# One streamed layer of stick-breaking attention, spatial gating and gated feed-forward

A Trainium2 kernel in Tile, and a series of changes to it. Each change is traced through the code, then its result is given.

The kernel holds the 256 prompt and 64 sample positions as 320 columns and streams every weight block from HBM over the SP queue. ScalarE and VectorE split weights and activations into F32R high and low halves, and in `block` TensorE adds three products per 128-deep chunk into one of three `acc` PSUM tiles. `block` advances a tick counter twice for each 2048-deep product, and `at` hangs the attention and spatial-gate steps on later ticks, so that they are issued between weight blocks. The pools give each tag a fixed number of SBUF or PSUM slots. The framework derives the semaphores from the recorded reads and writes, while `manual_schedule` and `keep_in_program_order` fix the order in chosen places.

## The reference

~~~python
import jax, jax.numpy as jnp
from jax import lax
import numpy as np
D_MODEL = 2048
BATCH = 1
SEQ = 256
DEPTH = 1
DEC_BATCH = 1
DEC_SEQ = 64
PAST_LEN = 256
CHUNK = 64
Q_BLOCK = 128
SB_HEAD_DIM = 128
SB_HEADS = D_MODEL // 256
SB_WIDTH = SB_HEADS * SB_HEAD_DIM
SGU_GROUP_DIM = 128
SGU_GROUPS = D_MODEL // 256
SGU_WIDTH = SGU_GROUPS * SGU_GROUP_DIM
SGU_LEN = 128
D_FF = -(-8 * D_MODEL // (3 * 256)) * 256
IN_COLS = 3 * SB_WIDTH + 2 * SGU_WIDTH + 2 * D_MODEL
EPS = 1e-6
kernel_name = "stickbreak_sgu_hybrid_stream_step"
def rmsnorm(x, g):
    x32 = x.astype(jnp.float32)
    y = x32 * lax.rsqrt(jnp.mean(x32 * x32, axis=-1, keepdims=True) + EPS)
    return (y * g.astype(jnp.float32)).astype(x.dtype)
def stick_breaking_block(q_blk, q_pos, k, v, k_pos):
    z = jnp.einsum('bqhd,bkhd->bhqk', q_blk.astype(jnp.float32), k.astype(jnp.float32)) * (SB_HEAD_DIM ** -0.5)
    mask = k_pos[None, :] < q_pos[:, None]
    log_beta = jax.nn.log_sigmoid(z)
    log_stay = jnp.where(mask, jax.nn.log_sigmoid(-z), 0.0)
    log_rest = lax.cumsum(log_stay, axis=3, reverse=True) - log_stay
    w = jnp.where(mask, jnp.exp(log_beta + log_rest), 0.0)
    o = jnp.einsum('bhqk,bkhd->bqhd', w, v.astype(jnp.float32))
    return o.astype(q_blk.dtype)
def stick_breaking_prompt(q, k, v):
    B, S = q.shape[0], q.shape[1]
    nb = S // Q_BLOCK
    pos = jnp.arange(S)
    qb = q.reshape(B, nb, Q_BLOCK, SB_HEADS, SB_HEAD_DIM).transpose(1, 0, 2, 3, 4)
    pb = pos.reshape(nb, Q_BLOCK)
    out = lax.map(lambda a: stick_breaking_block(a[0], a[1], k, v, pos), (qb, pb))
    return out.transpose(1, 0, 2, 3, 4).reshape(B, S, SB_HEADS, SB_HEAD_DIM)
def stick_breaking_sample(q, k_new, v_new, cache_k_l, cache_v_l):
    past = cache_k_l.shape[1]
    t = q.shape[1]
    k = jnp.concatenate([cache_k_l, k_new], axis=1)
    v = jnp.concatenate([cache_v_l, v_new], axis=1)
    return stick_breaking_block(q, past + jnp.arange(t), k, v, jnp.arange(past + t))
def spatial_gate(u, vn, w_s, b_s):
    B, T = vn.shape[0], vn.shape[1]
    L = min(T, SGU_LEN)
    nb = T // L
    c = jnp.arange(L) // CHUNK
    mask = c[None, :] <= c[:, None]
    w = jnp.where(mask, w_s[:, :L, :L], 0.0)
    vg = vn.reshape(B, nb, L, SGU_GROUPS, SGU_GROUP_DIM)
    s = jnp.einsum('gts,bnsgc->bntgc', w, vg) + b_s[:, :L].T[None, None, :, :, None]
    return u * s.reshape(B, T, SGU_WIDTH)
def layer(x, l, cache_k, cache_v, norm_mix, w_in, b_gate, sgu_norm, w_spatial, b_spatial,
          w_branch_a, w_branch_b, w_out, norm_ffn, w_gate_up, w_down):
    B, T = x.shape[0], x.shape[1]
    xn = rmsnorm(x, norm_mix[l])
    proj = xn @ w_in[l]
    q, k, v, u, vs, g = jnp.split(proj, [SB_WIDTH, 2 * SB_WIDTH, 3 * SB_WIDTH,
                                         3 * SB_WIDTH + SGU_WIDTH, 3 * SB_WIDTH + 2 * SGU_WIDTH], axis=-1)
    q = q.reshape(B, T, SB_HEADS, SB_HEAD_DIM)
    k = k.reshape(B, T, SB_HEADS, SB_HEAD_DIM)
    v = v.reshape(B, T, SB_HEADS, SB_HEAD_DIM)
    if cache_k is None:
        a = stick_breaking_prompt(q, k, v)
    else:
        a = stick_breaking_sample(q, k, v, cache_k[l], cache_v[l])
    a = a.reshape(B, T, SB_WIDTH)
    u = jax.nn.gelu(u)
    vs = rmsnorm(jax.nn.gelu(vs), sgu_norm[l])
    bb = spatial_gate(u, vs, w_spatial[l], b_spatial[l])
    gates = jax.nn.sigmoid(g + b_gate[l])
    g_a, g_b = gates[..., :D_MODEL], gates[..., D_MODEL:]
    merged = g_a * (a @ w_branch_a[l]) + g_b * (bb @ w_branch_b[l])
    h = x + merged @ w_out[l]
    hn = rmsnorm(h, norm_ffn[l])
    gu = hn @ w_gate_up[l]
    h = h + (jax.nn.silu(gu[..., :D_FF]) * gu[..., D_FF:]) @ w_down[l]
    return h, k, v, vs
def trunk(x, cache_k, cache_v, norm_mix, w_in, b_gate, sgu_norm, w_spatial, b_spatial,
          w_branch_a, w_branch_b, w_out, norm_ffn, w_gate_up, w_down, norm_final):
    ks, vs_list, svs = [], [], []
    for l in range(DEPTH):
        x, k, v, sv = layer(x, l, cache_k, cache_v, norm_mix, w_in, b_gate, sgu_norm, w_spatial,
                            b_spatial, w_branch_a, w_branch_b, w_out, norm_ffn, w_gate_up, w_down)
        ks.append(k)
        vs_list.append(v)
        svs.append(sv)
    return rmsnorm(x, norm_final), jnp.stack(ks), jnp.stack(vs_list), jnp.stack(svs)
def setup_inputs(seed: int = 0) -> dict:
    key = jax.random.key(seed)
    ks = jax.random.split(key, 20)
    f32 = jnp.float32
    n = lambda k, shape, s: (jax.random.normal(k, shape, f32) * s)
    return {
        "x_prompt": n(ks[0], (BATCH, SEQ, D_MODEL), 1.0),
        "x_sample": n(ks[1], (DEC_BATCH, DEC_SEQ, D_MODEL), 1.0),
        "cache_k": n(ks[2], (DEPTH, DEC_BATCH, PAST_LEN, SB_HEADS, SB_HEAD_DIM), 1.0),
        "cache_v": n(ks[3], (DEPTH, DEC_BATCH, PAST_LEN, SB_HEADS, SB_HEAD_DIM), 1.0),
        "norm_mix": 1.0 + n(ks[4], (DEPTH, D_MODEL), 0.02),
        "w_in": n(ks[5], (DEPTH, D_MODEL, IN_COLS), D_MODEL ** -0.5),
        "b_gate": n(ks[6], (DEPTH, 2 * D_MODEL), 0.02),
        "sgu_norm": 1.0 + n(ks[7], (DEPTH, SGU_WIDTH), 0.02),
        "w_spatial": n(ks[8], (DEPTH, SGU_GROUPS, SGU_LEN, SGU_LEN), SGU_LEN ** -0.5),
        "b_spatial": 1.0 + n(ks[9], (DEPTH, SGU_GROUPS, SGU_LEN), 0.1),
        "w_branch_a": n(ks[10], (DEPTH, SB_WIDTH, D_MODEL), SB_WIDTH ** -0.5),
        "w_branch_b": n(ks[11], (DEPTH, SGU_WIDTH, D_MODEL), SGU_WIDTH ** -0.5),
        "w_out": n(ks[12], (DEPTH, D_MODEL, D_MODEL), D_MODEL ** -0.5),
        "norm_ffn": 1.0 + n(ks[13], (DEPTH, D_MODEL), 0.02),
        "w_gate_up": n(ks[14], (DEPTH, D_MODEL, 2 * D_FF), D_MODEL ** -0.5),
        "w_down": n(ks[15], (DEPTH, D_FF, D_MODEL), D_FF ** -0.5),
        "norm_final": 1.0 + n(ks[16], (D_MODEL,), 0.02),
    }
def reference(x_prompt, x_sample, cache_k, cache_v, norm_mix, w_in, b_gate, sgu_norm, w_spatial,
              b_spatial, w_branch_a, w_branch_b, w_out, norm_ffn, w_gate_up, w_down, norm_final):
    y_prompt, k_prompt, v_prompt, _ = trunk(
        x_prompt, None, None, norm_mix, w_in, b_gate, sgu_norm, w_spatial, b_spatial,
        w_branch_a, w_branch_b, w_out, norm_ffn, w_gate_up, w_down, norm_final)
    y_sample, k_sample, v_sample, sgu_v_sample = trunk(
        x_sample, cache_k, cache_v, norm_mix, w_in, b_gate, sgu_norm, w_spatial, b_spatial,
        w_branch_a, w_branch_b, w_out, norm_ffn, w_gate_up, w_down, norm_final)
    return (y_prompt, y_sample, k_prompt, v_prompt, k_sample, v_sample, sgu_v_sample)
_drawn_inputs = setup_inputs
def setup_inputs(seed=0):
    import zlib
    import numpy as np
    out = dict(_drawn_inputs(seed))
    spreads = {}
    factors = {'norm_mix': 2.743, 'b_gate': 8.0, 'sgu_norm': 2.84, 'norm_ffn': 4.174, 'norm_final': 2.903}
    for name, (base, spread) in spreads.items():
        noise = np.random.default_rng([zlib.crc32(name.encode()), seed]).standard_normal(out[name].shape)
        drawn = base * np.exp(spread * noise) if base else spread * noise
        out[name] = __import__('jax').numpy.asarray(drawn.astype(out[name].dtype))
    for name, factor in factors.items():
        out[name] = (out[name] * factor).astype(out[name].dtype)
    return out
~~~

## The kernel

This version passes the check below.

~~~python
from contextlib import ExitStack
import concourse.bass as bass
import concourse.tile as tile
from concourse import mybir
from concourse.masks import make_identity
from concourse._compat import with_exitstack
F32 = mybir.dt.float32
F32R = mybir.dt.float32r
AF = mybir.ActivationFunctionType
ALU = mybir.AluOpType
P = 128
TP = 256
TS = 64
T = TP + TS
D = 2048
KD = D // P
H = 8
HALF = 8
FF = 5632
KF = FF // P
SLICES = ((0, 16), (16, 16), (32, 12))
PAST = 256
EPS = 1e-6
NEG = -1.0e30
QSCALE = 128.0 ** -0.5
WARM = 10
START_BUFS = 8
@with_exitstack
def stream_step(ctx: ExitStack, tc: tile.TileContext, xT, w_in, w_a, w_b, w_out, w_gu, w_down,
                gains, ws_t, bs, ck_t, cv, y_t, k_t, v_t, sv_t):
    nc = tc.nc
    pool = lambda name, bufs=1, **kw: ctx.enter_context(tc.tile_pool(name=name, bufs=bufs, **kw))
    const = pool("const")
    wraw = pool("wraw", 3)
    wsplit = pool("wsplit", 4)
    big = pool("big")
    tmp = pool("tmp", 2)
    psum = pool("psum", space=bass.MemoryType.PSUM)
    def acc():
        return psum.tile([P, 512], F32, tag="acc", bufs=3, name="acc")
    def aux():
        return psum.tile([P, 512], F32, tag="aux", bufs=4, name="aux")
    def aux1():
        return psum.tile([P, 512], F32, tag="aux1", bufs=1, name="aux1")
    state = {"tick": 0}
    later: dict[int, list] = {}
    def at(tick, fn, *a):
        assert tick > state["tick"], (tick, state["tick"])
        later.setdefault(tick, []).append((fn, a))
    def tick():
        state["tick"] += 1
        for fn, a in later.pop(state["tick"], ()):
            fn(*a)
    def weights(src, n, view=lambda t: t):
        raw = wraw.tile([P, HALF * P], F32, tag="raw", name="raw")
        d = nc.sync.dma_start(out=view(raw[:, : n * P]), in_=src)
        if state["tick"] < 4:
            tc.keep_in_program_order(d)
        wh = wsplit.tile([P, HALF * P], F32R, tag="wh", name="wh")
        wl = wsplit.tile([P, HALF * P], F32R, tag="wl", name="wl")
        nc.scalar.copy(out=wh[:, : n * P], in_=raw[:, : n * P])
        nc.vector.tensor_tensor(out=wl[:, : n * P], in0=raw[:, : n * P],
                                in1=wh[:, : n * P].bitcast(F32), op=ALU.subtract)
        return wh, wl
    def product(ps, w, j, x, first, last):
        wh, wl = w
        a, b = wh[:, j * P : (j + 1) * P], wl[:, j * P : (j + 1) * P]
        nc.tensor.matmul(ps[:, :T], a, x[0], start=first, stop=False)
        nc.tensor.matmul(ps[:, :T], a, x[1], start=False, stop=False)
        nc.tensor.matmul(ps[:, :T], b, x[0], start=False, stop=last)
    def block(src, act):
        ps = acc()
        nk = len(act)
        for k0 in range(0, nk, HALF):
            n = min(HALF, nk - k0)
            w = weights(src[:, k0 * P : (k0 + n) * P], n)
            for j in range(n):
                product(ps, w, j, act[k0 + j], k0 + j == 0, k0 + j == nk - 1)
            tick()
        return ps[:, :T]
    def slot(tag):
        return big.tile([P, T], F32R, tag=tag, bufs=32, name=tag)
    def pair(name):
        return big.tile([P, 2 * T], F32, tag="D", bufs=8, name=name)
    def halves(n, name):
        out, both = [], []
        for i in range(n):
            if i % 2 == 0:
                t = pair(name)
                both.append(t)
            out.append(t[:, i % 2 * T : (i % 2 + 1) * T])
        return out, both
    def split(tag, src):
        hi, lo = slot(tag), slot(tag)
        nc.scalar.copy(out=hi, in_=src)
        nc.vector.tensor_tensor(out=lo, in0=src, in1=hi.bitcast(F32), op=ALU.subtract)
        return hi, lo
    def gained(tag, src, gain):
        hi, lo = slot(tag), slot(tag)
        nc.scalar.activation(out=hi, in_=src, func=AF.Copy, scale=gain)
        nc.vector.scalar_tensor_tensor(out=lo, in0=src, scalar=gain, in1=hi.bitcast(F32),
                                       op0=ALU.mult, op1=ALU.subtract)
        return hi, lo
    def t320(tag, bufs=2, dt=F32):
        return tmp.tile([P, T], dt, tag=tag, bufs=bufs, name=tag)
    const.tile([P, 32], F32, name="margin")
    ones = const.tile([P, P], F32, name="ones")
    tc.keep_in_program_order(nc.gpsimd.memset(ones, 1.0))
    gain = const.tile([P, 88], F32, name="gain")
    nc.scalar.dma_start(out=gain, in_=gains)
    g_mix, g_ffn, g_fin = gain[:, 0:16], gain[:, 16:32], gain[:, 32:48]
    g_sgu, b_gate = gain[:, 48:56], gain[:, 56:88]
    eps_t = const.tile([P, 1], F32, name="eps_t")
    nc.gpsimd.memset(eps_t, EPS)
    warm = const.tile([P, 1], F32, name="warm")
    nc.scalar.activation(out=warm, in_=eps_t, func=AF.Square)
    ident = const.tile([P, P], F32, name="ident")
    make_identity(nc, ident)
    def newton(r, ms, e):
        nc.vector.reciprocal(out=r, in_=r)
        nc.vector.scalar_tensor_tensor(out=e, in0=ms, scalar=-0.5, in1=r, op0=ALU.mult, op1=ALU.mult)
        nc.vector.tensor_tensor(out=e, in0=e, in1=r, op=ALU.mult)
        nc.vector.scalar_tensor_tensor(out=r, in0=e, scalar=1.5, in1=r, op0=ALU.add, op1=ALU.mult)
    def rms(name, totals, width):
        ps = aux1()
        for i, t in enumerate(totals):
            nc.tensor.matmul(ps[:, :T], ones.bitcast(F32R), t, start=i == 0, stop=i == len(totals) - 1)
        ms = t320("ev")
        nc.vector.tensor_scalar(out=ms, in0=ps[:, :T], scalar1=1.0 / width, scalar2=EPS,
                                op0=ALU.mult, op1=ALU.add)
        r = const.tile([P, T], F32, tag="rms", bufs=2, name=name)
        nc.scalar.activation(out=r, in_=ps[:, :T], func=AF.Sqrt, bias=eps_t, scale=1.0 / width)
        newton(r, ms, t320("bb"))
        return r
    def sum_halves(t):
        hi, lo = (const.tile([P, T], F32R, tag=n, name=n) for n in ("sumh", "suml"))
        nc.vector.tensor_copy(hi, t)
        nc.vector.tensor_tensor(out=lo, in0=t, in1=hi.bitcast(F32), op=ALU.subtract)
        return hi, lo
    class Squares:
        def __init__(self, name):
            self.total = const.tile([P, T], F32, tag="total", bufs=2, name=name)
            self.n = 0
        def add(self, src, engine=None):
            if self.n == 0:
                nc.scalar.activation(out=self.total, in_=src, func=AF.Square)
            else:
                sq = t320("sq", 1)
                nc.scalar.activation(out=sq, in_=src, func=AF.Square)
                (engine or nc.gpsimd).tensor_tensor(out=self.total, in0=self.total, in1=sq, op=ALU.add)
            self.n += 1
    w_qkv = w_in[0 : 3 * H].rearrange("(b h) p k -> b p h k", h=H)
    xs = []
    first = [[acc(), acc()], [aux(), aux()], [aux(), aux()]]
    totx = const.tile([P, T], F32, tag="total", bufs=2, name="totx")
    xp = [pair("x") for _ in range(KD // 2)]
    dummy = aux1()
    unit = nc.const_aps.tensor(1.0, [P, P], F32)
    for _ in range(WARM):
        nc.tensor.matmul(dummy[:, :P], unit, unit, start=True, stop=True)
    def load_x(c, n):
        nc.sync.dma_start(out=xp[c // 2].rearrange("p (c t) -> p c t", c=2)[:, c % 2 : c % 2 + n, :],
                          in_=xT[:, c : c + n, :])
    def load_w(b, c, n):
        raw = spool.tile([P, HALF * P], F32, tag="raw0", bufs=START_BUFS, name="raw0")
        nc.sync.dma_start(out=raw[:, : 2 * n * P].rearrange("p (h k) -> p h k", h=2),
                          in_=w_qkv[b, :, 0:2, c * P : (c + n) * P])
        return raw
    def split_w(raw, n, chunks=None):
        w = ws[-1] if chunks and chunks.start else tuple(
            wsplit.tile([P, HALF * P], F32R, tag=t, name=t) for t in ("wh", "wl"))
        r, h, l = (t[:, : 2 * n * P].rearrange("p (h k) -> p h k", h=2) for t in (raw, *w))
        if chunks:
            r, h, l = (t[:, :, chunks.start * P : chunks.stop * P] for t in (r, h, l))
        nc.scalar.copy(out=h, in_=r)
        nc.vector.tensor_tensor(out=l, in0=r, in1=h.bitcast(F32), op=ALU.subtract)
        return w
    def use_w(b, wh, wl, c, n):
        for w, parts, last in ((wh, (0, 1), False), (wl, (0,), True)):
            for j in range(n):
                for h in range(2):
                    for i in parts:
                        nc.tensor.matmul(first[b][h][:, :T], w[:, (h * n + j) * P : (h * n + j + 1) * P],
                                         xs[c + j][i], start=not last and c + j + i == 0,
                                         stop=last and c + j == KD - 1)
    def x_split(c, n):
        for m in range(c, c + n):
            xs.append(gained("A", xp[m // 2][:, m % 2 * T : (m % 2 + 1) * T], g_mix[:, m : m + 1]))
    def squares(c, n):
        for x in xp[c // 2 : (c + n) // 2]:
            if x is xp[0]:
                nc.scalar.activation(out=sqx, in_=x, func=AF.Square)
            else:
                s = spool.tile([P, 2 * T], F32, tag="xx", bufs=1, name="xx")
                nc.scalar.activation(out=s, in_=x, func=AF.Square)
                nc.vector.tensor_tensor(out=sqx, in0=sqx, in1=s, op=ALU.add)
    ENGINES = {mybir.EngineType.SP, mybir.EngineType.Activation, mybir.EngineType.DVE, mybir.EngineType.PE}
    got = {}
    STEPS = ((0, 2), (2, 2), (4, 4), (8, 4), (12, 4))
    with tc.tile_pool(name="start", bufs=1) as spool, tc.manual_schedule(engines=ENGINES):
        sqx = spool.tile([P, 2 * T], F32, name="sqx")
        load_x(0, 2)
        raws = {(0, 0): load_w(0, 0, 2)}
        for b, c in ((1, 0), (2, 0)):
            raws[b, c] = load_w(b, c, 2)
        for i, (c, n) in enumerate(STEPS[1:], 1):
            for m in range(c, c + n, 2):
                load_x(m, 2)
            if c == 8:
                load_x(12, 2)
                load_x(14, 2)
            for b in range(3):
                raws[b, c] = load_w(b, c, n)
            if c == 8:
                break
        for b in range(3):
            raws[b, 12] = load_w(b, 12, 4)
        for c, n in STEPS:
            ws = []
            if c == 0:
                x_split(0, 1)
                ws.append(split_w(raws[0, 0], n, slice(0, 1)))
                x_split(1, 1)
                split_w(raws[0, 0], n, slice(1, 2))
            else:
                x_split(c, n)
                ws.append(split_w(raws[0, c], n))
            if c == 12:
                squares(12, 4)
                nc.vector.tensor_tensor(out=totx, in0=sqx[:, :T], in1=sqx[:, T:], op=ALU.add)
                hx = sum_halves(totx)
            for b in (1, 2):
                ws.append(split_w(raws[b, c], n))
            for b in range(3):
                use_w(b, *ws[b], c, n)
                if c == 12 and b == 1:
                    got["rx"] = rms("rx", hx, D)
            if c in (2, 4, 8):
                squares(0 if c == 2 else c, 4)
    attn = {}
    att_ctx = ExitStack()
    apool = att_ctx.enter_context(tc.tile_pool(name="attn", bufs=1))
    wst = apool.tile([P, H, P], F32, name="wst")
    bsb = apool.tile([P, H, P], F32, name="bsb")
    wso = apool.tile([P, H // 2, P], F32, name="wso")
    nc.gpsimd.memset(wso, 0.0)
    def gate_load():
        tc.keep_in_program_order(nc.sync.dma_start(out=wst.rearrange("p g t -> p (g t)"), in_=ws_t))
        nc.gpsimd.memset(wst[64:128, :, 0:64], 0.0)
        by_pair = ws_t.rearrange("p (g j t) -> j p g t", j=2, t=P)
        for j in range(2):
            r = slice(j * TS, (j + 1) * TS)
            nc.gpsimd.dma_start(out=wso[r, :, r], in_=by_pair[j, 0:TS, :, 0:TS])
    def bias_load():
        tc.keep_in_program_order(
            nc.sync.dma_start(out=bsb.rearrange("p g t -> p (g t)"), in_=bs.to_broadcast([P, H * P])))
    Z, KT = 384, T + PAST
    mdiag = apool.tile([P, P], F32, name="mdiag")
    nc.gpsimd.memset(mdiag, 0.0)
    nc.gpsimd.affine_select(out=mdiag, in_=mdiag, pattern=[[-1, P]], base=0, channel_multiplier=1,
                            compare_op=ALU.is_gt, fill=NEG)
    mown = apool.tile([P, TS], F32, name="mown")
    wown = apool.tile([P, P], F32, name="wown")
    nc.gpsimd.memset(wown, 0.0)
    ROWS = (slice(0, TS), slice(TS, P))
    for r in ROWS:
        nc.gpsimd.tensor_copy(mown[r, :], mdiag[r, r])
    def att_new(p):
        attn[p] = {"q": apool.tile([P, 2, T], F32, tag="q", bufs=2, name="q"),
                   "k": apool.tile([P, 2, KT], F32, tag="k", bufs=2, name="k"),
                   "v": apool.tile([P, 2, T], F32, tag="v", bufs=2, name="v")}
    U16 = mybir.dt.uint16
    def planes(name, n):
        return pair(name)[:, 0:n].bitcast(U16).rearrange("p (w n) -> p w n", w=2)
    def apart(to, src):
        nc.scalar.copy(out=to, in_=src.bitcast(U16).rearrange("p (n w) -> p w n", w=2))
    def turn(src):
        to = planes("turned", src.shape[2])
        flat = lambda t: t.rearrange("p w n -> p (w n)")
        tc.keep_in_program_order(nc.sync.dma_start(
            out=flat(to).rearrange("p (b r) -> p b r", r=P), in_=flat(src), transpose=True))
        return to
    def together(to, src):
        nc.vector.tensor_copy(to.bitcast(U16).rearrange("p (n w) -> p w n", w=2), src)
    def att_keys(p):
        tc.keep_in_program_order(nc.sync.dma_start(
            out=attn[p]["k"][:, :, T:KT],
            in_=ck_t[:, 2 * p * PAST : (2 * p + 2) * PAST].rearrange("p (h t) -> p h t", h=2)))
    def att_rows(p):
        cvt = attn[p]["cv"] = apool.tile([P, 2, 2, P], F32, tag="cv", name="cv")
        tc.keep_in_program_order(nc.sync.dma_start(out=cvt.rearrange("p i h d -> p i (h d)"),
                                                   in_=cv[:, :, 2 * p * P : (2 * p + 2) * P]))
    def parts(src):
        n = src.free_size()
        hi, lo = (slot("B")[:, 0:n] for _ in range(2))
        view = lambda t: t.rearrange("p (j d) -> p j d", j=src.shape[1]) if len(src.shape) == 3 else t
        nc.scalar.copy(out=view(hi), in_=src)
        nc.vector.tensor_tensor(out=view(lo), in0=src, in1=view(hi.bitcast(F32)), op=ALU.subtract)
        return hi, lo
    THREE = ((0, 0), (0, 1), (1, 0))
    def att_parts(p):
        s = attn[p]
        s["qp"] = parts(s["q"][:, :, P:TP])
        s["kp"] = [parts(s["k"][:, j, 0:TP]) for j in range(2)]
    def att_scores(p):
        s = attn[p]
        q, k, qp = s["q"], s["k"], s["qp"]
        za, zs = (aux(), aux()), aux()
        for j in range(2):
            nc.tensor.matmul(za[j][:, 0:P], q[:, j, 0:P], k[:, j, 0:P], start=True, stop=True)
            for a, b in THREE:
                nc.tensor.matmul(za[j][:, P:Z], qp[a][:, j * P : (j + 1) * P], s["kp"][j][b], start=a + b == 0, stop=a == 1)
        for j, r in enumerate(ROWS):
            nc.tensor.matmul(zs[r, 0 : KT - TP], q[:, j, TP:T], k[:, j, TP:KT], start=True, stop=True)
        z = s["z"] = pair("z0"), pair("z1")[:, 0 : Z + TS]
        for j in range(2):
            diag = [t[:, 0:Z].rearrange("p (i t) -> p i t", i=3)[:, 0:3:2, :] for t in (z[j], za[j])]
            nc.vector.tensor_tensor(out=diag[0], in0=diag[1], in1=mdiag.unsqueeze(1).broadcast_to([P, 2, P]), op=ALU.add)
            nc.vector.tensor_copy(z[j][:, P : 2 * P], za[j][:, P : 2 * P])
        nc.vector.tensor_tensor(out=z[1][:, Z:], in0=zs[:, 0:TS], in1=mown, op=ALU.add)
        nc.vector.tensor_copy(z[0][:, Z:], zs[:, TS : TS + PAST])
        es = []
        for zz in z:
            e = pair("e")[:, : zz.shape[1]]
            nc.scalar.activation(out=e, in_=zz, func=AF.Abs)
            nc.scalar.activation(out=e, in_=e, func=AF.Exp, scale=-1.0)
            nc.scalar.activation(out=e, in_=e, func=AF.Ln, bias=1.0)
            nc.vector.scalar_tensor_tensor(out=e, in0=zz, scalar=0.0, in1=e, op0=ALU.max, op1=ALU.add)
            es.append(e)
        for j, lo, hi, begin in ((0, 0, P, 0.0), (0, P, Z, 0.0), (1, 0, P, 0.0), (1, P, Z, 0.0),
                                 (1, Z, Z + TS, 0.0), (0, Z, Z + PAST, es[1][:, Z : Z + 1])):
            back = es[j][:, lo:hi][:, ::-1]
            nc.vector.tensor_tensor_scan(out=back, data0=ones[:, 0:1].broadcast_to([P, hi - lo]), data1=back,
                                         initial=begin, op0=ALU.mult, op1=ALU.add)
        for zz, e in zip(z, es):
            nc.vector.tensor_tensor(out=zz, in0=zz, in1=e, op=ALU.subtract)
        nc.scalar.activation(out=z[0], in_=z[0], func=AF.Exp)
        nc.scalar.activation(out=z[1][:, 0:Z], in_=z[1][:, 0:Z], func=AF.Exp)
        for r in ROWS:
            nc.scalar.activation(out=wown[r, r], in_=z[1][r, Z:], func=AF.Exp)
        y = s["wp"] = planes("wp0", 5 * P), planes("wp1", 4 * P)
        apart(y[0], z[0])
        apart(y[1][:, :, 0:Z], z[1][:, 0:Z])
        apart(y[1][:, :, Z:], wown)
    def att_turn(p, what):
        s = attn[p]
        s[what] = [turn(t) for t in ((s["vp"],) if what == "vt" else s["wp"])]
    def att_join(p, what):
        s = attn[p]
        t = s[what]
        if what == "vt":
            av = s["av"] = apool.tile([P, 5 * P], F32, tag="av", name="av")
            together(av, t[0])
            s["ap"] = parts(av[:, 0 : 4 * P].rearrange("p (j d) -> p j d", j=2)[:, :, 0:P])
        else:
            wt = s["wt"] = apool.tile([P, 9 * P], F32, tag="wt", name="wt")
            together(wt[:, 0 : 5 * P], t[0])
            together(wt[:, 5 * P :], t[1])
            s["tp"] = [parts(wt[:, j * 5 * P : j * 5 * P + TP]) for j in range(2)]
    def att_out(p):
        s = attn.pop(p)
        wt, av, cvt = s["wt"], s["av"], s["cv"]
        po = aux1(), aux()
        mm = lambda out, a, b, first, last: nc.tensor.matmul(out, a, b, start=first, stop=last, skip_group_check=True)
        mm(po[0][:, TP : TP + P], av[:, 4 * P :], wt[:, 8 * P :], True, False)
        for j, r in enumerate(ROWS):
            for i in range(2):
                lo = Z + i * P + j * TS
                mm(po[0][:, TP + j * TS : TP + (j + 1) * TS], cvt[:, i, j, :], wt[:, lo : lo + TS], False, i == 1)
        for j in range(2):
            w = wt[:, j * 5 * P : j * 5 * P + Z]
            for a, b in THREE:
                mm(po[j][:, 0:TP], s["ap"][a][:, j * P : (j + 1) * P], s["tp"][j][b], a + b == 0, False)
            mm(po[j][:, P:TP], av[:, (2 * j + 1) * P : (2 * j + 2) * P], w[:, TP:], False, True)
        aT[2 * p] = split("B", po[0][:, 0:T])
        hi, lo = aT[2 * p + 1] = slot("B"), slot("B")
        for r, src in ((slice(0, TP), po[1][:, 0:TP]), (slice(TP, T), po[0][:, T : T + TS])):
            nc.scalar.copy(out=hi[:, r], in_=src)
            nc.vector.tensor_tensor(out=lo[:, r], in0=src, in1=hi[:, r].bitcast(F32), op=ALU.subtract)
    aT: dict[int, tuple] = {}
    def head_out(name, ps, h):
        s = attn[h // 2]
        o = s[name][:, h % 2, 0:T]
        if name == "q":
            nc.vector.scalar_tensor_tensor(out=o, in0=ps, scalar=QSCALE, in1=got["rx"],
                                           op0=ALU.mult, op1=ALU.mult)
        else:
            nc.vector.tensor_tensor(out=o, in0=ps, in1=got["rx"], op=ALU.mult)
            nc.gpsimd.dma_start(out=(k_t if name == "k" else v_t)[h], in_=o)
        if name == "v":
            j = h % 2
            if j == 0:
                s["vp"] = planes("vp", 5 * P)
            apart(s["vp"][:, :, j * TP : (j + 1) * TP], o[:, 0:TP])
            apart(s["vp"][:, :, 4 * P + j * TS : 4 * P + (j + 1) * TS], o[:, TP:T])
    def first_out():
        for name, b in (("q", 0), ("k", 1), ("v", 2)):
            for h in range(2):
                head_out(name, first[b][h][:, :T], h)
    def attend(p, now):
        at(now + 2, att_scores, p)
        at(now + 5, att_turn, p, "vt")
        at(now + 11, att_rows, p)
        at(now + 8, att_join, p, "vt")
        at(now + 12, att_turn, p, "wt")
        at(now + 14, att_join, p, "wt")
        at(now + 16, att_out, p)
    att_new(0)
    at(state["tick"] + 1, first_out)
    at(state["tick"] + 2, att_parts, 0)
    at(state["tick"] + 2, att_keys, 0)
    attend(0, state["tick"] + 2)
    at(state["tick"] + 14, gate_load)
    at(state["tick"] + 16, bias_load)
    for h in range(2, H):
        if h % 2 == 0:
            att_new(h // 2)
            at(state["tick"] + 11, att_keys, h // 2)
        for name, b in (("k", 1), ("q", 0), ("v", 2)):
            head_out(name, block(w_in[b * H + h], xs), h)
        if h % 2:
            att_parts(h // 2)
            attend(h // 2, state["tick"])
    sq = Squares("sq_v")
    vs, _ = halves(H, "vs")
    for g in range(H):
        ps = block(w_in[4 * H + g], xs)
        t = t320("ev")
        nc.vector.tensor_tensor(out=t, in0=ps, in1=got["rx"], op=ALU.mult)
        nc.scalar.activation(out=vs[g], in_=t, func=AF.Gelu_apprx_tanh)
        sq.add(vs[g])
    hv = sum_halves(sq.total)
    us, _ = halves(H, "us")
    bT: dict[int, tuple] = {}
    vplane, vturned, vnat = {}, {}, {}
    def sgu_norm():
        got["rv"] = rms("rv", hv, H * P)
    def sgu_gain(p):
        own = apool.tile([P, 2, T], F32, tag="q", bufs=2, name="vown")[:, 0, 0:P]
        for j in range(2):
            g = 2 * p + j
            for out, r in ((vs[g][:, 0:TP], slice(0, TP)), (own[:, j * TS : (j + 1) * TS], slice(TP, T))):
                nc.vector.scalar_tensor_tensor(out=out, in0=vs[g][:, r], scalar=g_sgu[:, g : g + 1],
                                               in1=got["rv"][:, r], op0=ALU.mult, op1=ALU.mult)
            nc.gpsimd.dma_start(out=sv_t[g], in_=own[:, j * TS : (j + 1) * TS])
        y = vplane[p] = planes("vsp", 5 * P)
        for j in range(2):
            apart(y[:, :, j * TP : (j + 1) * TP], vs[2 * p + j][:, 0:TP])
        apart(y[:, :, 4 * P :], own)
    def sgu_turn(p):
        vturned[p] = turn(vplane.pop(p))
    def sgu_join(p):
        t = apool.tile([P, 5 * P], F32, tag="av", name="vsn") if p % 2 else apool.tile([P, 9 * P], F32, tag="wt", name="vsn")
        together(t[:, 0 : 5 * P], vturned.pop(p))
        vnat[p] = t[:, 0 : 5 * P].rearrange("p (i d) -> p i d", i=5)
    def sgu_mix(p):
        vn = vnat.pop(p)
        pg = [aux(), aux()]
        nc.tensor.matmul(pg[0][:, 256:384], vn[:, 4], wso[:, p], start=True, stop=True)
        for i in range(4):
            nc.tensor.matmul(pg[i // 2][:, i % 2 * P : (i % 2 + 1) * P], vn[:, i], wst[:, 2 * p + i // 2, :],
                             start=True, stop=True)
        for j in range(2):
            g = 2 * p + j
            b = t320("bb")
            nc.vector.tensor_tensor(out=b[:, 0:TP].rearrange("p (i t) -> p i t", i=2),
                                    in0=pg[j][:, 0:TP].rearrange("p (i t) -> p i t", i=2),
                                    in1=bsb[:, g : g + 1, :].broadcast_to([P, 2, P]), op=ALU.add)
            nc.vector.tensor_tensor(out=b[:, TP:T], in0=pg[0][:, TP + j * TS : TP + (j + 1) * TS],
                                    in1=bsb[:, g, 0:TS], op=ALU.add)
            nc.vector.tensor_tensor(out=b, in0=b, in1=us[g], op=ALU.mult)
            bT[g] = split("B", b)
    base = state["tick"]
    at(base + 1, sgu_norm)
    for p, mix in enumerate((9, 11, 14, 18)):
        at(base + 1 + 3 * p, sgu_gain, p)
        at(base + 6 + 3 * p, sgu_turn, p)
        at(base + (8, 10, 13, 16)[p], sgu_join, p)
        at(base + mix, sgu_mix, p)
    for g in range(H):
        ps = block(w_in[3 * H + g], xs)
        t = t320("ev")
        nc.vector.tensor_tensor(out=t, in0=ps, in1=got["rx"], op=ALU.mult)
        nc.scalar.activation(out=us[g], in_=t, func=AF.Gelu_apprx_tanh)
    mctx = ExitStack()
    merged = []
    for m in range(KD):
        gate = []
        for i in range(2):
            ps = block(w_in[5 * H + i * KD + m], xs)
            t = t320("ev")
            nc.vector.tensor_tensor(out=t, in0=ps, in1=got["rx"], op=ALU.mult)
            gt = t320(f"gate{i}", 1)
            nc.scalar.activation(out=gt, in_=t, func=AF.Sigmoid, bias=b_gate[:, i * KD + m : i * KD + m + 1])
            gate.append(gt)
        if m == 0:
            att_ctx.close()
            mpool = mctx.enter_context(tc.tile_pool(name="merged", bufs=1))
        ps = block(w_a[m], [aT[h] for h in range(H)])
        t = t320("mg", 1)
        nc.vector.tensor_tensor(out=t, in0=ps, in1=gate[0], op=ALU.mult)
        ps = block(w_b[m], [bT[g] for g in range(H)])
        nc.vector.tensor_tensor(out=gate[1], in0=ps, in1=gate[1], op=ALU.mult)
        nc.vector.tensor_tensor(out=t, in0=t, in1=gate[1], op=ALU.add)
        hi = mpool.tile([P, T], F32R, tag="C", bufs=32, name="mh")
        lo = mpool.tile([P, T], F32R, tag="C", bufs=32, name="ml")
        nc.scalar.copy(out=hi, in_=t)
        nc.vector.tensor_tensor(out=lo, in0=t, in1=hi.bitcast(F32), op=ALU.subtract)
        merged.append((hi, lo))
    (hs, ypair), hg = halves(KD, "h"), []
    sq = Squares("sq_h")
    for m in range(KD):
        x = t320("xr")
        tc.keep_in_program_order(nc.sync.dma_start(out=x, in_=xT[:, m, :]))
        ps = block(w_out[m], merged)
        nc.vector.tensor_tensor(out=hs[m], in0=ps, in1=x, op=ALU.add)
        hg.append(gained("A", hs[m], g_ffn[:, m : m + 1]))
        sq.add(hs[m], nc.vector if m == KD - 1 else None)
    hh = sum_halves(sq.total)
    mctx.close()
    at(state["tick"] + 2, lambda: got.update(rh=rms("rh", hh, D)))
    sqf = Squares("sq_f")
    last = const.tile([P, T], F32, name="last")
    mhalf = const.tile([P, 3], F32, name="mhalf")
    nc.gpsimd.memset(mhalf, -0.5)
    PIECES = (slice(P, T), slice(0, P))
    keep = tc.keep_in_program_order
    def busy(n):
        d = aux()
        for _ in range(n):
            keep(nc.tensor.matmul(d[:, 0:P], ones, hs[0][:, 0:P], start=True, stop=True))
    for s0, n in SLICES:
        act = []
        pend = []
        def finish(pg, pu):
            t = t320("ev")
            nc.vector.tensor_tensor(out=t, in0=pg, in1=got["rh"], op=ALU.mult)
            nc.scalar.activation(out=t, in_=t, func=AF.Silu)
            u = t320("bb")
            nc.vector.tensor_tensor(out=u, in0=pu, in1=got["rh"], op=ALU.mult)
            nc.vector.tensor_tensor(out=u, in0=u, in1=t, op=ALU.mult)
            act.append(split("B", u))
        for j in range(s0, s0 + n):
            pg = block(w_gu[j], hg)
            pu = block(w_gu[KF + j], hg)
            finish(pg, pu)
        for m in range(KD):
            ps = block(w_down[m][:, s0 * P : (s0 + n) * P], act)
            if s0 + n == KF and m == KD - 1:
                for r in PIECES:
                    keep(nc.vector.tensor_tensor(out=hs[m][:, r], in0=ps[:, r], in1=hs[m][:, r], op=ALU.add))
                    nc.scalar.activation(out=last[:, r], in_=hs[m][:, r], func=AF.Square)
            else:
                nc.vector.tensor_tensor(out=hs[m], in0=ps, in1=hs[m], op=ALU.add)
            if s0 + n < KF:
                continue
            if m < KD - 1:
                sqf.add(hs[m], nc.vector)
            keep(nc.vector.tensor_scalar(out=hs[m], in0=hs[m], scalar1=g_fin[:, m : m + 1], scalar2=None,
                                         op0=ALU.mult))
    spans = ((192, slice(2, 3)), (128, slice(1, 2)), (0, slice(0, 1)))
    ps = aux1()
    for i, t in enumerate((sqf.total, last)):
        for t0, c in spans:
            keep(nc.tensor.matmul(ps[:, c], t[:, t0 : t0 + P], ones[:, 0:1], start=i == 0 and t0 == 192, stop=i == 1,
                                  skip_group_check=True))
        if i == 0:
            busy(1)
    ms, r = (const.tile([P, 3], F32, name=f"col{i}") for i in range(2))
    nc.vector.tensor_scalar(out=ms, in0=ps[:, 0:3], scalar1=1.0 / D, scalar2=EPS, op0=ALU.mult, op1=ALU.add)
    nc.gpsimd.tensor_tensor(out=r, in0=ms, in1=mhalf, op=ALU.pow)
    busy(4)
    rf = aux()
    for t0, c in spans:
        keep(nc.tensor.matmul(rf[:, t0 : t0 + P], r[:, c].to_broadcast([P, P]), ident, start=True, stop=True))
    for i in range(KD):
        nc.vector.tensor_tensor(out=hs[i], in0=hs[i], in1=rf[:, :T], op=ALU.mult)
    done = 0
    for n in (1, 1, 2, 2, 2, 2, 2, 2, 1, 1):
        y = ypair[done // 2].rearrange("p (c t) -> p c t", c=2)[:, done % 2 : done % 2 + n, :]
        nc.sync.dma_start(out=y_t[:, done : done + n, :], in_=y)
        done += n
def _blocks(w):
    k, c = w.shape
    return w.reshape(k // P, P, c // P, P).transpose(2, 1, 0, 3).reshape(c // P, P, k)
def _columns(v):
    return v.reshape(-1, P).T
def kernel(**inputs):
    import numpy as np
    import concourse.bacc as bacc
    from concourse.bass_utils import run_bass_kernel_spmd
    a = {k: np.asarray(v) for k, v in inputs.items()}
    x = np.concatenate([a["x_prompt"][0], a["x_sample"][0]], axis=0)
    arrays = {
        "xT": x.T.reshape(KD, P, T).transpose(1, 0, 2),
        "w_in": _blocks(a["w_in"][0]),
        "w_a": _blocks(a["w_branch_a"][0]),
        "w_b": _blocks(a["w_branch_b"][0]),
        "w_out": _blocks(a["w_out"][0]),
        "w_gu": _blocks(a["w_gate_up"][0]),
        "w_down": _blocks(a["w_down"][0]),
        "gains": np.concatenate([_columns(a[n].reshape(-1)) for n in
                                 ("norm_mix", "norm_ffn", "norm_final", "sgu_norm", "b_gate")], axis=1),
        "ws_t": a["w_spatial"][0].transpose(2, 0, 1).reshape(P, H * P),
        "bs": a["b_spatial"][0].reshape(1, H * P),
        "ck_t": a["cache_k"][0, 0].transpose(2, 1, 0).reshape(P, H * PAST),
        "cv": a["cache_v"][0, 0].reshape(2, P, H * P).transpose(1, 0, 2),
    }
    arrays = {n: np.ascontiguousarray(v) for n, v in arrays.items()}
    outs = {"y_t": (P, KD, T), "k_t": (H, P, T), "v_t": (H, P, T), "sv_t": (H, P, TS)}
    nc = bacc.Bacc("TRN2", target_bir_lowering=False, num_devices=1)
    args = [nc.dram_tensor(n, v.shape, F32, kind="ExternalInput").ap() for n, v in arrays.items()]
    args += [nc.dram_tensor(n, s, F32, kind="ExternalOutput").ap() for n, s in outs.items()]
    with tile.TileContext(nc) as tc:
        stream_step(tc, *args)
    r = run_bass_kernel_spmd(nc, [arrays], core_ids=[0]).results[0]
    def rows(t):
        return np.ascontiguousarray(t.transpose(2, 0, 1))
    y, k, v, sv = rows(r["y_t"].transpose(1, 0, 2)), rows(r["k_t"]), rows(r["v_t"]), rows(r["sv_t"])
    return (
        y[:TP].reshape(1, TP, D), y[TP:].reshape(1, TS, D),
        k[:TP].reshape(1, 1, TP, H, P), v[:TP].reshape(1, 1, TP, H, P),
        k[TP:].reshape(1, 1, TS, H, P), v[TP:].reshape(1, 1, TS, H, P),
        sv.reshape(1, 1, TS, H * P),
    )
~~~

## The check

Each version is built for the chip and then run in the instruction-level simulator with its race detector on. The run must end, and the outputs must be finite and agree with the reference within bounds. A version can fail by a data race (a PSUM bank conflict among them), a semaphore race, a deadlock, NaN or inf, wrong values, a read of memory that it has not written, or a refusal by the build. The simulator fills memory that was never written with NaN and refuses most reads of bytes that still belong to an earlier tile. Tile gives a tile its slot at its first write; tiles of one tag take their slots in the order in which the code first writes them, while other ready work may be reordered; a deadlock over slots is found when the kernel is built.

## Change 1, to the kernel above

~~~diff
--- before.py
+++ after.py
@@ -124,7 +124,7 @@
     def rms(name, totals, width):
         ps = aux1()
         for i, t in enumerate(totals):
-            nc.tensor.matmul(ps[:, :T], ones.bitcast(F32R), t, start=i == 0, stop=i == len(totals) - 1)
+            nc.tensor.matmul(ps[:, :T], ones, t, start=i == 0, stop=i == len(totals) - 1)
         ms = t320("ev")
         nc.vector.tensor_scalar(out=ms, in0=ps[:, :T], scalar1=1.0 / width, scalar2=EPS,
                                 op0=ALU.mult, op1=ALU.add)
~~~

The change passes `ones` to the matmul in `rms` as plain F32 instead of through `bitcast(F32R)`, while the totals stay the F32R halves from `sum_halves`. Two things are to be checked: whether the matmul accepts the dtypes of `ones` and `t` as one operand pair, and whether `ps` still gathers the full sum of the high and low halves.

`ones` is `const.tile([P, P], F32, name="ones")`, so the stationary operand now enters with dtype F32. At the first call, `got["rx"] = rms("rx", hx, D)`, `t` runs over the pair that `sum_halves(totx)` returns, and both tiles are made as `const.tile([P, T], F32R, tag=n, name=n)`. The moving operand is F32R. A matmul with a float32 or float32r input must have the same dtype on both sides; an equal width of four bytes is not enough. The rest of the kernel keeps to this: `product` pairs F32R `wh` and `wl` with F32R `x`, and the warm-up pairs `unit` with `unit`.

The sum in `ps` is not at fault. Two totals give i = 0 with `start` and i = 1 with `stop`, both on columns 0 to 319 of one 512-column bank, so the halves would add up to the whole.

The matmul at i = 0 of the `rx` call is the first with the mixed pair, and the build stops at that line.

Verdict: the build refuses it.

Result: the version was refused by the build.

~~~text
AssertionError: matmul: lhsT has dtype dt.float32 and rhs dt.float32r; when either input is float32 or float32r both must have the same dtype (the compiler back end fails NEFF generation with NCC_IBIR034 "Mixing of 32-bit and non-32-bit Matmult inputs not supported"); tensor_copy one operand into a tile of the other's dtype
  line 615, in kernel: stream_step(tc, *args)
  line 237, in stream_step: got["rx"] = rms("rx", hx, D)
  line 127, in rms: nc.tensor.matmul(ps[:, :T], ones, t, start=i == 0, stop=i == len(totals) - 1)
~~~

## Change 2, to the kernel above

~~~diff
--- before.py
+++ after.py
@@ -302,23 +302,35 @@
         s = attn[p]
         s["qp"] = parts(s["q"][:, :, P:TP])
         s["kp"] = [parts(s["k"][:, j, 0:TP]) for j in range(2)]
+        own = s["qs"] = slot("B")[:, 0 : 4 * TS].rearrange("p (j w t) -> p j w t", j=2, w=2)
+        new = s["q"][:, :, TP:T]
+        nc.scalar.copy(out=own[:, :, 0], in_=new)
+        nc.vector.tensor_tensor(out=own[:, :, 1], in0=new, in1=own[:, :, 0].bitcast(F32), op=ALU.subtract)
+        s["ks"] = [parts(s["k"][:, j, TP:KT]) for j in range(2)]
     def att_scores(p):
         s = attn[p]
         q, k, qp = s["q"], s["k"], s["qp"]
-        za, zs = (aux(), aux()), aux()
+        za, zs = (aux(), aux()), (aux(), aux())
         for j in range(2):
             nc.tensor.matmul(za[j][:, 0:P], q[:, j, 0:P], k[:, j, 0:P], start=True, stop=True)
             for a, b in THREE:
                 nc.tensor.matmul(za[j][:, P:Z], qp[a][:, j * P : (j + 1) * P], s["kp"][j][b], start=a + b == 0, stop=a == 1)
-        for j, r in enumerate(ROWS):
-            nc.tensor.matmul(zs[r, 0 : KT - TP], q[:, j, TP:T], k[:, j, TP:KT], start=True, stop=True)
+        for j in range(2):
+            for b in range(2):
+                nc.tensor.matmul(zs[j][:, 0 : KT - TP], s["qs"][:, j].rearrange("p w t -> p (w t)"), s["ks"][j][b],
+                                 start=b == 0, stop=b == 1)
         z = s["z"] = pair("z0"), pair("z1")[:, 0 : Z + TS]
         for j in range(2):
             diag = [t[:, 0:Z].rearrange("p (i t) -> p i t", i=3)[:, 0:3:2, :] for t in (z[j], za[j])]
             nc.vector.tensor_tensor(out=diag[0], in0=diag[1], in1=mdiag.unsqueeze(1).broadcast_to([P, 2, P]), op=ALU.add)
             nc.vector.tensor_copy(z[j][:, P : 2 * P], za[j][:, P : 2 * P])
-        nc.vector.tensor_tensor(out=z[1][:, Z:], in0=zs[:, 0:TS], in1=mown, op=ALU.add)
-        nc.vector.tensor_copy(z[0][:, Z:], zs[:, TS : TS + PAST])
+        low = t320("low", 1)
+        for j, r in enumerate(ROWS):
+            nc.scalar.copy(out=low[r, :], in_=zs[j][ROWS[1 - j], 0:T])
+        for j, r in enumerate(ROWS):
+            nc.vector.tensor_tensor(out=z[0][r, Z:], in0=zs[j][r, TS : TS + PAST], in1=low[r, TS:], op=ALU.add)
+            nc.vector.tensor_tensor(out=z[1][r, Z:], in0=zs[j][r, 0:TS], in1=low[r, 0:TS], op=ALU.add)
+        nc.vector.tensor_tensor(out=z[1][:, Z:], in0=z[1][:, Z:], in1=mown, op=ALU.add)
         es = []
         for zz in z:
             e = pair("e")[:, : zz.shape[1]]
~~~

The change splits the sample queries and keys into F32R halves in `att_parts`, forms their scores in two `zs` tiles, and adds the row halves through a new `low` tile. Two things are to be checked: whether SBUF has room for the new `low` tag in `tmp`, and whether `att_keys` writes `k[:, :, T:KT]` ahead of the read in `att_parts` for every pair.

`t320("low", 1)` gives `tmp`, which lives for the whole kernel, an eleventh slot of 320 × 4 = 1,280 bytes. `tmp` then takes 14,080 bytes per partition, `wraw` 12,288, `wsplit` 32,768, `big` 64 × 1,280 + 8 × 2,560 = 102,400, and `const` 10,624 with its small tiles padded to 32 bytes. That is 172,160 bytes. The Trainium skill, "SBUF — State Buffer", puts the usable space at about 208 KiB, 212,992 bytes, so no more than 40,832 remain. After `att_ctx.close()` the pool `merged` needs 32 `C` slots, 40,960 bytes. It cannot be placed.

For pairs 1 to 3 `att_keys` runs in the 11th tick of the pair and `att_parts` follows the 12th. For pair 0 both stand in tick 2, `att_parts` registered first. Its new read of `k` columns 256 to 575 precedes the DMA that writes 320 to 575, a second fault. The simulator runs after the build, and placing the pools belongs to the build, so `merged` stops the version first.

Verdict: the build refuses it.

Result: the version was refused by the build.

~~~text
ValueError: Not enough space for pool "merged" with 40 kb per partition, max_allocated=0 in MemoryType.SB. There was 39.71875 kb per partition left
  Pool allocated at kernel.py:510
  line 627, in kernel: stream_step(tc, *args)
~~~

## Change 3, to the kernel above

~~~diff
--- before.py
+++ after.py
@@ -302,23 +302,35 @@
         s = attn[p]
         s["qp"] = parts(s["q"][:, :, P:TP])
         s["kp"] = [parts(s["k"][:, j, 0:TP]) for j in range(2)]
+        own = s["qs"] = slot("B")[:, 0 : 4 * TS].rearrange("p (j w t) -> p j w t", j=2, w=2)
+        new = s["q"][:, :, TP:T]
+        nc.scalar.copy(out=own[:, :, 0], in_=new)
+        nc.vector.tensor_tensor(out=own[:, :, 1], in0=new, in1=own[:, :, 0].bitcast(F32), op=ALU.subtract)
+        s["ks"] = [parts(s["k"][:, j, TP:KT]) for j in range(2)]
     def att_scores(p):
         s = attn[p]
         q, k, qp = s["q"], s["k"], s["qp"]
-        za, zs = (aux(), aux()), aux()
+        za, zs = (aux(), aux()), (aux(), aux())
         for j in range(2):
             nc.tensor.matmul(za[j][:, 0:P], q[:, j, 0:P], k[:, j, 0:P], start=True, stop=True)
             for a, b in THREE:
                 nc.tensor.matmul(za[j][:, P:Z], qp[a][:, j * P : (j + 1) * P], s["kp"][j][b], start=a + b == 0, stop=a == 1)
-        for j, r in enumerate(ROWS):
-            nc.tensor.matmul(zs[r, 0 : KT - TP], q[:, j, TP:T], k[:, j, TP:KT], start=True, stop=True)
+        for j in range(2):
+            for b in range(2):
+                nc.tensor.matmul(zs[j][:, 0 : KT - TP], s["qs"][:, j].rearrange("p w t -> p (w t)"), s["ks"][j][b],
+                                 start=b == 0, stop=b == 1)
         z = s["z"] = pair("z0"), pair("z1")[:, 0 : Z + TS]
         for j in range(2):
             diag = [t[:, 0:Z].rearrange("p (i t) -> p i t", i=3)[:, 0:3:2, :] for t in (z[j], za[j])]
             nc.vector.tensor_tensor(out=diag[0], in0=diag[1], in1=mdiag.unsqueeze(1).broadcast_to([P, 2, P]), op=ALU.add)
             nc.vector.tensor_copy(z[j][:, P : 2 * P], za[j][:, P : 2 * P])
-        nc.vector.tensor_tensor(out=z[1][:, Z:], in0=zs[:, 0:TS], in1=mown, op=ALU.add)
-        nc.vector.tensor_copy(z[0][:, Z:], zs[:, TS : TS + PAST])
+        low = t320("mg", 1)
+        for j, r in enumerate(ROWS):
+            nc.scalar.copy(out=low[r, :], in_=zs[j][ROWS[1 - j], 0:T])
+        for j, r in enumerate(ROWS):
+            nc.vector.tensor_tensor(out=z[0][r, Z:], in0=zs[j][r, TS : TS + PAST], in1=low[r, TS:], op=ALU.add)
+            nc.vector.tensor_tensor(out=z[1][r, Z:], in0=zs[j][r, 0:TS], in1=low[r, 0:TS], op=ALU.add)
+        nc.vector.tensor_tensor(out=z[1][:, Z:], in0=z[1][:, Z:], in1=mown, op=ALU.add)
         es = []
         for zz in z:
             e = pair("e")[:, : zz.shape[1]]
@@ -407,8 +419,8 @@
         at(now + 16, att_out, p)
     att_new(0)
     at(state["tick"] + 1, first_out)
+    at(state["tick"] + 1, att_keys, 0)
     at(state["tick"] + 2, att_parts, 0)
-    at(state["tick"] + 2, att_keys, 0)
     attend(0, state["tick"] + 2)
     at(state["tick"] + 14, gate_load)
     at(state["tick"] + 16, bias_load)
~~~

The change forms the sample scores from F32R halves in two `zs` tiles, adds row halves through a tile of tag `mg`, and schedules `att_keys(0)` one tick earlier. Two things are to be checked: whether `att_keys` fills `k[:, :, T:KT]` before `att_parts` reads it for every pair, and whether the 32 slots of tag `B` cover all halves live at once.

Tick 1 now lists `first_out`, then `att_keys` for pair 0; `att_parts` stands in tick 2. `first_out` writes `k` columns 0 to 319 and the DMA columns 320 to 575 of both heads, so the read of `TP:KT` is recorded after both writers and waits for them. Pairs 1 to 3 span six blocks of two ticks: `att_keys` runs in the 11th, `att_parts` after the 12th.

`att_parts` takes 11 `B` slots (two `qp`, four `kp`, one `qs`, four `ks`), last read in `att_scores` two ticks later. `ap` takes 2 and `tp` 4 until `att_out`, which leaves 4 `aT` tiles per pair. The attention peak is tick 38: 8 `aT`, 6 of pair 2 and 11 of pair 3, or 25. After the last `att_out` 16 `aT` remain, and 16 `bT` make exactly 32. Each release lies earlier in code order than the write that needs it.

`za` and `zs` fill the four `aux` slots, and every `low` is read before the next `mg` tile is written.

Verdict: it passes the check.

Result: the version passed the check.

## Change 4, to the kernel above

~~~diff
--- before.py
+++ after.py
@@ -23,7 +23,7 @@
 EPS = 1e-6
 NEG = -1.0e30
 QSCALE = 128.0 ** -0.5
-WARM = 10
+WARM = 9
 START_BUFS = 8
 @with_exitstack
 def stream_step(ctx: ExitStack, tc: tile.TileContext, xT, w_in, w_a, w_b, w_out, w_gu, w_down,
@@ -103,7 +103,6 @@
         return hi, lo
     def t320(tag, bufs=2, dt=F32):
         return tmp.tile([P, T], dt, tag=tag, bufs=bufs, name=tag)
-    const.tile([P, 32], F32, name="margin")
     ones = const.tile([P, P], F32, name="ones")
     tc.keep_in_program_order(nc.gpsimd.memset(ones, 1.0))
     gain = const.tile([P, 88], F32, name="gain")
@@ -124,7 +123,7 @@
     def rms(name, totals, width):
         ps = aux1()
         for i, t in enumerate(totals):
-            nc.tensor.matmul(ps[:, :T], ones.bitcast(F32R), t, start=i == 0, stop=i == len(totals) - 1)
+            nc.tensor.matmul(ps[:, :T], ones, t, start=i == 0, stop=i == len(totals) - 1)
         ms = t320("ev")
         nc.vector.tensor_scalar(out=ms, in0=ps[:, :T], scalar1=1.0 / width, scalar2=EPS,
                                 op0=ALU.mult, op1=ALU.add)
@@ -132,11 +131,6 @@
         nc.scalar.activation(out=r, in_=ps[:, :T], func=AF.Sqrt, bias=eps_t, scale=1.0 / width)
         newton(r, ms, t320("bb"))
         return r
-    def sum_halves(t):
-        hi, lo = (const.tile([P, T], F32R, tag=n, name=n) for n in ("sumh", "suml"))
-        nc.vector.tensor_copy(hi, t)
-        nc.vector.tensor_tensor(out=lo, in0=t, in1=hi.bitcast(F32), op=ALU.subtract)
-        return hi, lo
     class Squares:
         def __init__(self, name):
             self.total = const.tile([P, T], F32, tag="total", bufs=2, name=name)
@@ -228,13 +222,12 @@
             if c == 12:
                 squares(12, 4)
                 nc.vector.tensor_tensor(out=totx, in0=sqx[:, :T], in1=sqx[:, T:], op=ALU.add)
-                hx = sum_halves(totx)
             for b in (1, 2):
                 ws.append(split_w(raws[b, c], n))
             for b in range(3):
                 use_w(b, *ws[b], c, n)
                 if c == 12 and b == 1:
-                    got["rx"] = rms("rx", hx, D)
+                    got["rx"] = rms("rx", [totx], D)
             if c in (2, 4, 8):
                 squares(0 if c == 2 else c, 4)
     attn = {}
@@ -429,12 +422,11 @@
         nc.vector.tensor_tensor(out=t, in0=ps, in1=got["rx"], op=ALU.mult)
         nc.scalar.activation(out=vs[g], in_=t, func=AF.Gelu_apprx_tanh)
         sq.add(vs[g])
-    hv = sum_halves(sq.total)
     us, _ = halves(H, "us")
     bT: dict[int, tuple] = {}
     vplane, vturned, vnat = {}, {}, {}
     def sgu_norm():
-        got["rv"] = rms("rv", hv, H * P)
+        got["rv"] = rms("rv", [sq.total], H * P)
     def sgu_gain(p):
         own = apool.tile([P, 2, T], F32, tag="q", bufs=2, name="vown")[:, 0, 0:P]
         for j in range(2):
@@ -515,10 +507,9 @@
         ps = block(w_out[m], merged)
         nc.vector.tensor_tensor(out=hs[m], in0=ps, in1=x, op=ALU.add)
         hg.append(gained("A", hs[m], g_ffn[:, m : m + 1]))
-        sq.add(hs[m], nc.vector if m == KD - 1 else None)
-    hh = sum_halves(sq.total)
+        sq.add(hs[m])
     mctx.close()
-    at(state["tick"] + 2, lambda: got.update(rh=rms("rh", hh, D)))
+    at(state["tick"] + 1, lambda: got.update(rh=rms("rh", [sq.total], D)))
     sqf = Squares("sq_f")
     last = const.tile([P, T], F32, name="last")
     mhalf = const.tile([P, 3], F32, name="mhalf")
~~~

The change drops `sum_halves` and `margin`, feeds F32 totals to the matmul with F32 `ones`, runs one fewer warm-up matmul, moves the last `sq_h` addition to GpSimd, and computes `rh` a tick earlier. Two things are to be checked: whether each deferred `sq.total` names the intended finished sum when `rms` runs, and whether the operand dtypes in `rms` agree at all three calls.

`sgu_norm` and the `rh` lambda look up `sq` when they run. `sgu_norm` runs in the first tick of the `us` loop, after the eight `sq_v` additions; `sq = Squares("sq_h")` comes only after the `merged` loop. The lambda runs in the first tick of `block(w_gu[0], hg)`, after all 16 `sq_h` additions, and the next object is named `sqf`. `finish` first reads `got["rh"]` after two blocks, four ticks. The last addition on GpSimd touches SBUF only, and its write of `total` is a recorded dependency of the matmul. Two `total` slots suffice: `totx` is last read for `rx`, before `sq_h` is written, and the `sq_v` sum for `rv`, before `sq_f` is.

`ones` is F32, and `totx` and both `sq.total` tiles are F32, so each of the three calls has an equal pair. A one-element list makes `start` and `stop` both true, over 320 columns of one bank, and each total enters whole.

`margin` has no reader or writer, and nothing reads `dummy`.

Verdict: it passes the check.

Result: the version passed the check.

## Change 5, on top of change 3

~~~diff
--- before.py
+++ after.py
@@ -306,6 +306,8 @@
         new = s["q"][:, :, TP:T]
         nc.scalar.copy(out=own[:, :, 0], in_=new)
         nc.vector.tensor_tensor(out=own[:, :, 1], in0=new, in1=own[:, :, 0].bitcast(F32), op=ALU.subtract)
+    def att_past(p):
+        s = attn[p]
         s["ks"] = [parts(s["k"][:, j, TP:KT]) for j in range(2)]
     def att_scores(p):
         s = attn[p]
@@ -410,6 +412,7 @@
             for h in range(2):
                 head_out(name, first[b][h][:, :T], h)
     def attend(p, now):
+        at(now + 1, att_past, p)
         at(now + 2, att_scores, p)
         at(now + 5, att_turn, p, "vt")
         at(now + 11, att_rows, p)
~~~

The change moves the split of `k[:, j, TP:KT]` into `s["ks"]` out of `att_parts` into a new `att_past`, scheduled at `now + 1` by `attend`. Two things are to be checked: whether `att_past` runs after `att_keys` and before `att_scores` for every pair, and whether the new order of first writes in tag `B` always finds a slot that can be freed.

`attend(p, now)` is called with `now` at ticks 2, 12, 24 and 36, so `att_past` runs at 3, 13, 25 and 37. `att_keys` runs at 1, 11, 23 and 35, and `head_out` has written columns 0 to 319 of both heads of `k` before `att_parts`. Every column of `TP:KT` is written before `att_past` reads it, and nothing writes that `k` tile afterwards. `att_scores`, which reads `s["ks"]`, runs at 4, 14, 26 and 38, one tick after the entry is set.

`att_parts` now makes seven `B` tiles and `att_past` four, one tick later. Between those two calls stand at most one `head_out`, one `cv` load and block work, none of which takes a `B` slot, so the sequence `qp`, `kp`, `qs`, `ks` of first writes is kept. The fullest pair is the last: 8 `aT` and 2 `ap` tiles, then 17 at tick 36, 21 at 37, and 25 when `att_join` adds four `tp` at 38, just before `att_scores` reads the eleven for the last time. Of 32 slots seven stay free.

Verdict: it passes the check.

Result: the version passed the check.
